# A change to a kernel

A Trainium2 kernel in raw Bass. Each change is traced through the code before it is run; then its result is given, and at the end why.

## The inputs

From the reference program:

~~~python
D_MODEL = 1024
BATCH = 1
SEQ = 1024
DEPTH = 1
GRID_W = 64
CTX_LEN = 256
D_MIX = D_MODEL
D_MLSTM = D_MIX // 2
D_CONV = D_MIX - D_MLSTM
M_HEADS = 4
V_DIM = D_MLSTM // M_HEADS
QK_DIM = V_DIM // 2
D_QK = M_HEADS * QK_DIM
N_GATES = 4 * M_HEADS
CHUNK = 128
CONV_WIDTH = 31
N_EXPERTS = 64
TOP_K = 8
D_EXPERT = D_MODEL // 4
D_SHARED = D_EXPERT
ROUTE_SCALE = 2.5
EXPERT_BLOCK = 128
EPS = 1e-6
IN_SPLITS = (D_QK, 2 * D_QK, 2 * D_QK + D_MLSTM, 2 * D_QK + 2 * D_MLSTM,
             2 * D_QK + 2 * D_MLSTM + N_GATES, 2 * D_QK + 2 * D_MLSTM + N_GATES + D_CONV)
D_IN = 2 * D_QK + 2 * D_MLSTM + N_GATES + 2 * D_CONV
CHUNK_2 = 64
LEFT_CHUNKS = 8
BAND = LEFT_CHUNKS + 1
ATTN_HEADS = 8
HEAD_DIM = 64
D_ATTN = ATTN_HEADS * HEAD_DIM
MAX_REL = 256
REL_FUTURE = CHUNK_2 - 1
N_REL = REL_FUTURE + MAX_REL + 1
D_SSM = D_MODEL // 2
SSM_GROUP = 16
SSM_GROUPS = D_SSM // SSM_GROUP
SSM_STATE = 64
STEP_MIN = 0.001
STEP_MAX = 0.1
N_BRANCH = 2
N_GROUPS = 4
TOP_K_2 = 2
def setup_inputs(seed=0):
    out = dict(first_inputs(seed))
    for name, value in second_inputs(seed + 1).items():
        if name != "x":
            out[name + "_2"] = value
    return out
def setup_inputs(seed=0):
    import zlib
    import numpy as np
    out = dict(_drawn_inputs(seed))
    spreads = {}
    factors = {'conv_ln_b': 2.819,
     'mix_norm_gain_2': 3.657,
     'b_gate_2': 8.0,
     'q_gain_2': 8.0,
     'k_gain_2': 5.985,
     'rel_bias_2': 5.44,
     'ssm_lambda_re_2': 64.0,
     'ssm_log_step_2': 18.887,
     'ssm_b_re_2': 31.728,
     'ssm_b_im_2': 24.624,
     'ssm_c_re_2': 28.848,
     'ssm_c_im_2': 24.952,
     'b_glu_2': 23.275,
     'group_bias_2': 46.705,
     'expert_bias_2': 33.413,
     'ssm_lambda_im_2': 6.289,
     'ffn_norm_gain_2': 4.721}
    for name, (base, spread) in spreads.items():
        noise = np.random.default_rng([zlib.crc32(name.encode()), seed]).standard_normal(out[name].shape)
        drawn = base * np.exp(spread * noise) if base else spread * noise
        out[name] = jnp.asarray(drawn.astype(out[name].dtype))
    for name, factor in factors.items():
        out[name] = (out[name] * factor).astype(out[name].dtype)
    return out
~~~

## The kernel

This version passes the check below. Parts that the changes do not touch are left out, as marked.

~~~python
import math
from contextlib import ExitStack
import concourse.bass as bass
from concourse import mybir
F32 = mybir.dt.float32
F32R = mybir.dt.float32r
I32 = mybir.dt.int32
ACT = mybir.ActivationFunctionType
ALU = mybir.AluOpType
AX_X = mybir.AxisListType.X
P = 128
D = 1024
KD = D // P
T = 1024
NT = T // P
# ... lines 16 to 35 left out
class Chain:
    def __init__(self, nc, name):
        self.sem, self.n = nc.alloc_semaphore(name), 0
    def then(self, ins):
        self.n += 1
        return ins.then_inc(self.sem, 1)
    def wait(self, eng):
        eng.wait_ge(self.sem, self.n)
    def link(self, eng, ins):
        self.then(ins)
        self.wait(eng)
# ... lines 47 to 50 left out
    s.nc, s.A, s.out = nc, A, out
    sb = lambda name, shape, dt=F32: nc.alloc_sbuf_tensor(name, shape, dt)
    s.psum = nc.alloc_psum_tensor("psum", [P, 8 * 512], F32)
    s.bank = [s.psum[:, i * 512:(i + 1) * 512] for i in range(8)]
    s.ident = sb("ident", [P, P])
    s.ones = sb("ones", [P, P])
# ... lines 57 to 80 left out
def sem(s, name):
    s.sems.append(s.nc.alloc_semaphore(name))
    return s.sems[-1]
# ... lines 84 to 87 left out
def here(s):
# ... lines 89 to 91 left out
class Opening:
    def __init__(self, s):
# ... lines 94 to 103 left out
        self.landed = [sem(s, f"norm_landed{i}") for i in range(n)]
# ... lines 105 to 114 left out
        return self.s.x[:, i, :] if i < NT else self.s.ctx_tok[:, i - NT, :]
    def piece(self, i):
        return slice(32 * i, 32 * i + 2)
# ... lines 118 to 128 stand in the diff
        sp.wait_ge(self.ada_done, 1)
        for t in range(NC):
            sp.dma_start(s.ctx_tok[:, t, :], A["ctx"][0, t * P:(t + 1) * P, :]).then_inc(self.landed[NT + t], 16)
        s.mixer_weights.load(sp, 1, C_QK, "qk")
    def constants(self, pool):
        s, c = self.s, self.s.pool_c
        c.then(pool.memset(s.ident[:, :], 0.0))
        c.then(pool.memset(s.ones[:, :], 1.0))
        c.then(pool.memset(s.tri_le[:, :], 1.0))
        c.then(pool.memset(s.tri_ge[:, :], 1.0))
        c.wait(pool)
        pool.affine_select(out=s.ident[:, :], in_=s.ident[:, :], compare_op=ALU.not_equal, fill=1.0,
                           base=0, pattern=[[-1, P]], channel_multiplier=1).then_inc(self.consts_set, 1)
        pool.affine_select(out=s.tri_le[:, :], in_=s.tri_le[:, :], compare_op=ALU.is_ge, fill=0.0,
                           base=0, pattern=[[1, P]], channel_multiplier=-1).then_inc(self.consts_set, 1)
        pool.affine_select(out=s.tri_ge[:, :], in_=s.tri_ge[:, :], compare_op=ALU.is_ge, fill=0.0,
                           base=0, pattern=[[-1, P]], channel_multiplier=1).then_inc(self.consts_set, 1)
# ... lines 146 to 198 left out
    def squares_act(self, act, part):
        for i in self.PARTS[part][1::2]:
            act.wait_ge(self.landed[i], 16)
            if i >= 2:
                act.wait_ge(self.summed_a, i // 2)
            act.activation(self.sq[:, 0, :], self.tile(i), ACT.Square, accum_out=self.ss[:, i:i + 1]).then_inc(self.summed_a, 1)
    def squares_dve(self, dve, part):
        for i in self.PARTS[part][0::2]:
            dve.wait_ge(self.landed[i], 16)
            if i >= 2:
                dve.wait_ge(self.summed_v, i // 2)
            dve.scalar_tensor_tensor(self.sq[:, 1, :], self.tile(i), 1.0, self.tile(i), ALU.mult, ALU.mult,
                                     accum_out=self.ss[:, i:i + 1]).then_inc(self.summed_v, 1)
    def columns(self, ap, part):
        return ap[:, self.PARTS[part].start:self.PARTS[part].stop]
    def inverse(self, dve, part):
        half = self.PARTS[part].stop // 2
        dve.wait_ge(self.summed_a, half)
        dve.wait_ge(self.summed_v, half)
        ss = self.columns(self.ss, part)
        self.s.dve_c.link(dve, dve.tensor_scalar(ss, ss, 1.0 / D, EPS, ALU.mult, ALU.add))
        dve.reciprocal(ss, ss).then_inc(self.inverted, 1)
    def root(self, act, part):
        act.wait_ge(self.inverted, part + 1)
        act.activation(self.columns(self.rs, part), self.columns(self.ss, part), ACT.Sqrt).then_inc(self.rooted, 1)
    def scale_dve(self, dve, part):
        dve.wait_ge(self.rooted, part + 1)
        for i in self.PARTS[part][0::2]:
            dve.tensor_scalar(self.tile(i), self.tile(i), self.rs[:, i:i + 1], None, ALU.mult).then_inc(self.scaled_v, 1)
    def scale_act(self, act, part):
        act.wait_ge(self.rooted, part + 1)
        for i in self.PARTS[part][1::2]:
            act.activation(self.tile(i), self.tile(i), ACT.Copy, scale=self.rs[:, i:i + 1]).then_inc(self.scaled_a, 1)
    def scalar_first(self, act):
        s, A, v1, v2 = self.s, self.s.A, self.v1, self.v2
# ... lines 234 to 250 left out
        for r, n in ((16, "q_gain_2"), (17, "k_gain_2")):
            for h in range(2):
                vec(v2[r:r + 1, h * 64:h * 64 + 64], A[n])
# ... lines 254 to 266 stand in the diff
        self.scale_act(act, 1)
    def vector_first(self, dve):
        s, c = self.s, self.s.dve_c
        dve.wait_ge(self.consts_set, 3)
        dve.wait_ge(self.vecs_turned, 1)
# ... lines 272 to 282 stand in the diff
            to = split(s.mod[:, i])
            got = s.bank[1][:, 32:64].rearrange("p (m i h j) -> p i h m j", i=2, h=2, j=2)[:, i]
            column = lambda v: split(s.vec[:, v:v + KD].rearrange("p (m o) -> p m o", o=1).to_broadcast([P, KD, 2]))
# ... lines 286 to 293 stand in the diff
        self.scale_dve(dve, 1)
class LaterSections:
    TILES, KH = 8, KD // 2
    def __init__(self, s, at, slots, products, part, gain_row):
        self.s, self.at, self.slots, self.products, self.part, self.gain_row = s, at, slots, products, part, gain_row
# ... lines 299 to 302 left out
    def load(self, pool):
        A, s = self.s.A, self.s
        src = A["w_ada"][0].rearrange("(h k p) n -> h p k n", p=P, h=2)
        for h in range(2):
            c0 = (2 + 3 * h) * D
            pool.dma_start(s.gpost[:, h, :], A["b_ada"][0:1, c0:c0 + D].to_broadcast([P, D])).then_inc(self.rows_in, 16)
        n_gain = 0
        for q in range(2 * self.TILES):
# ... lines 311 to 318 left out
            if kh == 0 and (2 + j // 2) % 3 == 2:
# ... lines 320 to 322 left out
                pool.dma_start(self.gain_row[:, j % 2, :], A[name][0:1, (j % 2) * 512:(j % 2) * 512 + 512].to_broadcast([P, 512])).then_inc(self.gain_in[j % 2], 16)
# ... lines 324 to 326 left out
    def multiply(self, act, q):
# ... lines 328 to 337 left out
        act.sem_inc(self.ada_used, 1)
    def add(self, pool, q):
        j, kh = divmod(q, 2)
        to = self.part[:, j % 2, :]
        if kh == 0 and j >= 2:
            pool.wait_ge(self.tile_done, self.at[j - 2] + 1)
        for k in range(self.KH):
            n = self.KH * q + k
            pool.wait_ge(self.product_ready, n + 1)
            if kh == 0 and k == 0:
                pool.tensor_copy(to, self.products[:, n % 2, :]).then_inc(self.added, 1)
            else:
                pool.wait_ge(self.added, n)
                pool.tensor_tensor(to, to, self.products[:, n % 2, :], ALU.add).then_inc(self.added, 1)
# ... lines 352 to 359 left out
    def finish(self, dve, j, bank):
# ... lines 361 to 369 left out
        else:
            col = lambda v: s.vec[:, v + 4 * half:v + 4 * half + 4]
# ... lines 372 to 375 left out
        dve.sem_inc(self.finished, 1)
def project_plan():
    gab = lambda m, between=(): [("gb", m, 0), ("ga", m, 0), *between, ("gb", m, 1), ("ga", m, 1)]
    last = [entry for i, part in enumerate((("gb", 3, 0), ("ga", 3, 0), ("gb", 3, 1), ("ga", 3, 1))) for entry in (part, ("gate", i, 0))]
# ... lines 380 to 389 left out
def stage_project(s):
    nc, A = s.nc, s.A
    plan = project_plan()
    by_act = ("kt", "gb", "turn_a")
    place = []
# ... lines 395 to 397 left out
        place.append(count[kind in by_act])
# ... lines 399 to 404 left out
    with nc.sbuf_tensor("b_gt", [P, 2, N_GT], F32) as b_gt:
        weights, ring, w_ready = s.mixer_weights, s.mixer_weights.ring, s.mixer_weights.ready
# ... lines 407 to 414 left out
        with nc.Block() as block, nc.sbuf_tensor("w_gt", [P, KD, N_GT], F32) as w_gt, \
                nc.sbuf_tensor("ada_part", [P, 2, 512], F32) as part, \
# ... lines 417 to 657 left out
        c.link(act, act.activation(AB, AB, ACT.Exp, scale=-1.0))
# ... lines 659 to 721 left out
    def load(self, sp, slot, c0, name, to=0, n=512):
# ... lines 723 to 734 left out
    sb = lambda name, shape: s.mixer.enter_context(nc.sbuf_tensor(name, shape, F32))
# ... lines 736 to 742 left out
    s.E, s.EM, s.MX, s.EI, s.EN, s.WS, s.EA = (sb(n, [P, STEPS, 2, H1]) for n in ("E", "EM", "MX", "EI", "EN", "WS", "EA"))
# ... lines 744 to 747 left out
    s.lists = MaximaLists(s)
# ... lines 749 to 754 left out
        sb = lambda name, shape: s.mixer.enter_context(s.nc.sbuf_tensor(name, shape, F32))
# ... lines 756 to 775 left out
        R = lambda ap: ap.bitcast(F32R)
# ... lines 777 to 818 left out
        sb = lambda n, shape: stack.enter_context(nc.sbuf_tensor(n, shape, F32))
# ... lines 820 to 822 left out
        R = lambda ap: ap.bitcast(F32R)
# ... lines 824 to 970 left out
                def weights(v):
                    k = pairs[P0 + v][2]
                    dve.wait_ge(exp_ready, 2 * (v + 1))
                    dve.wait_ge(scores_done, v + 1)
                    if v >= 2:
                        dve.wait_ge(num_done, v - 1)
                    dve.tensor_tensor(pt[:, v % 2, :, :], both(0)[:, :, 0:P], decay[:, v // 2 % 2, 2 * k:2 * k + 2, :],
                                      ALU.mult).then_inc(pt_ready, 1)
# ... lines 979 to 1081 left out
        place = lambda n, shape, to: nc.alloc_sbuf_tensor_at(f"{name}_{n}", shape, F32, offset=to)
# ... lines 1083 to 1090 left out
        self.landed = [nc.alloc_semaphore(f"{name}_w_in{i}") for i in range(early)] + [None] * (KD // 2 - early)
        self.first_cut, self.first_ready = nc.alloc_semaphore(f"{name}_first_cut"), nc.alloc_semaphore(f"{name}_first_ready")
    R = staticmethod(lambda ap: ap.bitcast(F32R))
# ... lines 1094 to 1117 left out
class OutNorm:
    LAG = 2
    def __init__(self, s, name, stack, src_T, src_low, weights, x_src, gain, shift, rows_to, keep, router, src_high=None, post=None, bias_src=None, y=None):
        self.s, self.src_T, self.src_low, self.weights, self.x_src = s, src_T, src_low, weights, x_src
        self.columns = (gain, shift) if shift else (gain,)
        self.shift, self.rows_to, self.keep, self.router, self.bias_src = shift, rows_to, keep, router, bias_src
        nc = s.nc
        sb = lambda n, shape, dt=F32: stack.enter_context(nc.sbuf_tensor(f"{name}_{n}", shape, dt))
# ... lines 1126 to 1159 left out
    R = staticmethod(lambda ap: ap.bitcast(F32R))
# ... lines 1161 to 1190 left out
        for part in range(3):
# ... lines 1192 to 1198 left out
        R = self.R
# ... lines 1200 to 1286 left out
        s, R = self.s, self.R
# ... lines 1288 to 1302 left out
        def root(sums, inverted, rooted, t):
            act.wait_ge(inverted, t + 1)
            act.activation(sums[:, t:t + 1], sums[:, t:t + 1], ACT.Sqrt).then_inc(rooted, 1)
# ... lines 1306 to 1360 left out
    def add(self, eng, t):
        if t < 2:
            eng.wait_ge(self.x_in, 16 * NT)
        eng.wait_ge(self.y_scaled, t + 1)
        x = self.s.x[:, t, :]
        eng.tensor_tensor(x, x, self.y[:, t % self.SLOTS, :], ALU.add).then_inc(self.added[t % 2], 1)
# ... lines 1367 to 1383 left out
    def inverse(self, dve, sums, summed, inverted, t):
        one = sums[:, t:t + 1]
        dve.wait_ge(summed, t + 1)
        self.s.dve_c.link(dve, dve.tensor_scalar(one, one, 1.0 / D, EPS, ALU.mult, ALU.add))
        dve.reciprocal(one, one).then_inc(inverted, 1)
# ... lines 1389 to 1465 left out
class Moe:
    def __init__(self, s, name, E, K, F, direct, acc=None, second=None):
        self.name, self.E, self.K, self.F = name, E, K, F
        self.NB = T * K // P + E
# ... lines 1470 to 1504 left out
        self.ig_set, self.ig_seen = sem(s, f"{name}_ig_set"), sem(s, f"{name}_ig_seen")
# ... lines 1506 to 1516 left out
        for part in (self.GATE, self.UP):
# ... lines 1518 to 1522 left out
    def cut_low(self, dve, e, r, i):
        part = (self.GATE, self.UP, self.DOWN)[i]
        at = r * 6144 + part.start
        hi = self.high_down[:, r * 2048:(r + 1) * 2048] if i == 2 else self.high[:, (r % 2) * 4096 + part.start:(r % 2) * 4096 + part.stop]
        if i == 2:
            dve.wait_ge(self.w_high_down, e + 1)
        else:
            dve.wait_ge(self.w_high, 2 * e + i + 1)
        dve.tensor_tensor(self.low[:, at:at + 2048].bitcast(F32R), self.raw[r][:, part], hi, ALU.subtract).then_inc(self.w_low, 1)
# ... lines 1532 to 1534 left out
    def place(self, dve, g, turns):
# ... lines 1536 to 1540 left out
    def place_first(self, dve):
        dve.wait_ge(self.gathered[0], 16)
        dve.tensor_copy(self.xg[:, :], self.landing[:, 0:D]).then_inc(self.moved, 1)
# ... lines 1544 to 1551 left out
    def take_low(self, dve, g, i):
        dve.wait_ge(self.xh_ready, 2 * g + i + 1)
        k = slice(4 * i, 4 * i + 4)
        dve.tensor_tensor(self.xg_low[:, k, :].bitcast(F32R), self.bx[i].rearrange("p (k n) -> p k n", k=4), self.xg_high[:, k, :], ALU.subtract).then_inc(self.xl_ready, 1)
# ... lines 1556 to 1558 left out
        for part, src in zip((self.GATE, self.UP), self.sources):
# ... lines 1560 to 1566 left out
class FirstWeights:
# ... lines 1568 to 1571 left out
        self.s, self.x_src, self.landed, self.x_landed = s, x_src, [sem(s, f"w2_first_in{h}") for h in range(2)], sem(s, "x2_in")
        self.cut, self.split = sem(s, "w2_first_cut"), sem(s, "w2_first_split")
        self.sums_in = [s.nc.alloc_semaphore(f"sums_in{t}") for t in range(self.SUMS)]
    def place(self, at):
# ... lines 1576 to 1585 left out
    def cut_low(self, dve, h):
        dve.wait_ge(self.cut, h + 1)
        half = slice(4 * h, 4 * h + 4)
        dve.tensor_tensor(self.low[:, half, :].bitcast(F32R), self.raw[:, half, :], self.high[:, half, :], ALU.subtract).then_inc(self.split, 1)
# ... lines 1590 to 1602 left out
    def wait(self, sp):
        for h in range(2):
            sp.wait_ge(self.landed[h], 16)
        sp.wait_ge(self.x_landed, 16 * self.TILES)
class Router1:
# ... lines 1608 to 1612 left out
        self.s, self.mo, E = s, mo, mo.E
        flat = s.x[:, 0, :]
        self.gate, self.mask = (flat[:, i * NT * E:(i + 1) * NT * E].rearrange("p (t e) -> p t e", e=E) for i in range(2))
        self.w_in, self.logits_done, self.scored = sem(s, "r_w_in"), sem(s, "r_logits_done"), sem(s, "r_scored")
        self.shared = Shared(s, mo)
    def hold(self, stack):
        E = self.mo.E
        sb = lambda n, shape: stack.enter_context(self.s.nc.sbuf_tensor(n, shape, F32))
# ... lines 1621 to 1624 left out
    def load(self, sp):
        A = self.s.A
        sp.dma_start(self.w[:, :, :], A["w_router"][0].rearrange("(p k) e -> p k e", p=P)).then_inc(self.w_in, 16)
        sp.dma_start(self.b[:, :], A["b_router"][0:1, :].to_broadcast([P, self.mo.E])).then_inc(self.w_in, 16)
# ... lines 1629 to 1644 left out
        s, E = self.s, self.mo.E
# ... lines 1646 to 1653 left out
        s, E, H = self.s, self.mo.E, self.HALF
# ... lines 1655 to 1661 left out
    def choose(self, dve, t):
        c = self.s.dve_c
        c.link(dve, dve.tensor_tensor(self.biased[:, t, :], self.score[:, t, :], self.b[:, :], ALU.add))
        c.link(dve, dve.max(self.top[:, t, :], self.biased[:, t, :]))
        c.then(dve.match_replace(out=self.rest[:, t, :], in_to_replace=self.top[:, t, :], in_values=self.biased[:, t, :], imm_value=NEG))
# ... lines 1667 to 1673 left out
    def finish(self, dve):
# ... lines 1675 to 1678 left out
        c.wait(dve)
# ... lines 1680 to 1685 left out
        c.wait(dve)
def dispatch_programs(s, mo, gate, mask, start, idx, row_w, side=None):
    nc = s.nc
    E, K, NB, name = mo.E, mo.K, mo.NB, mo.name
    TL, ND = mo.listed, mo.direct
    ROUND = 12582912.0
    TC = 16 // K
    R, CHUNKS = TC * K, ND // TC
    F = lambda ap: ap.bitcast(F32R)
    with ExitStack() as stack:
        sb = lambda n, shape, dt=F32: stack.enter_context(nc.sbuf_tensor(f"{name}_{n}", shape, dt))
        key, blocks, before = sb("key", [P, NT, E]), sb("blocks", [P, E]), sb("before", [P, NT + 1, E])
        ends, base, keys = sb("ends", [P, E + 1]), sb("base", [P, E]), sb("keys", [P, NT, 8])
        tok_i, col_i = sb("tok_i", [P, NT], I32), sb("col_i", [P, P], I32)
        tok, col = sb("tok", [P, NT]), sb("col", [P, P])
        place, of_block = sb("place", [P, R]), sb("of_block", [P, R])
# ... lines 1702 to 1707 stand in the diff
            keys_ready, empty_ready, table_set, scattered, read_back = (
                sem(s, f"{name}_{x}") for x in ("keys_ready", "empty_ready", "table_set", "scattered", "read_back"))
        ranks_done, direct_ready, direct_used, turned, iotas, idx_set, blank = (
            sem(s, f"{name}_{x}") for x in ("ranks_done", "direct_ready", "direct_used", "tab_turned", "iotas", "idx_set", "blank"))
        lists = s.bank[0][:, 0:3 * NB]
        def gpsimd(pool):
            pool.iota(tok_i[:, :], pattern=[[P, NT]], base=0, channel_multiplier=1).then_inc(iotas, 1)
            pool.iota(col_i[:, :], pattern=[[1, P]], base=0, channel_multiplier=0).then_inc(iotas, 1)
            if TL:
                pool.iota(empty_i[:, :], pattern=[[0, P]], base=T, channel_multiplier=0).then_inc(iotas, 1)
                pool.wait_ge(table_set, 16)
                for t in range(TL):
                    pool.wait_ge(keys_ready, t + 1)
                    for k in range(K):
                        pool.indirect_dma_start(mo.table, bass.IndirectOffsetOnAxis(ap=dest[:, t, k:k + 1], axis=0),
                                                pair[:, t, k, :], None, bounds_check=NB * P - 1).then_inc(scattered, 16)
            pool.wait_ge(idx_set, 1)
# ... lines 1725 to 1728 left out
        def sync(sp):
            if TL:
                sp.wait_ge(empty_ready, 1)
                sp.dma_start(mo.table.rearrange("(b s) c -> b (s c)", s=P),
                             empty[0:NB, :, :].rearrange("b s c -> b (s c)")).then_inc(table_set, 16)
            for e in range(2):
                mo.load(sp, e, e)
            if side:
                side.store(sp, 0, NT // 2)
            if TL:
                sp.wait_ge(scattered, 16 * TL * K)
                sp.dma_start(back[0:NB, :, :].rearrange("b s c -> b (s c)"),
                             mo.table.rearrange("(b s) c -> b (s c)", s=P)).then_inc(read_back, 16)
            if side:
                side.store(sp, NT // 2, NT)
            sp.wait_ge(mo.moved, 1)
            for e in (2, 3):
                mo.load(sp, e, e)
        def tensor(pe):
            def add(q):
                pe.wait_ge(direct_ready, q + 1)
                for j in range(R):
                    last = pe.matmul(lists, F(here[:, j, :]), F(value[:, j, :, :].rearrange("p c b -> p (c b)")),
# ... lines 1752 to 1758 stand in the diff
                    if i == 3:
                        add(0)
# ... lines 1761 to 1767 stand in the diff
                side.down(pe, side.HALF, side.EARLY)
            if TL:
                pe.wait_ge(read_back, 16)
                for n, c in enumerate((0, 2)):
                    last = pe.matmul(lists[:, n * NB:(n + 1) * NB], back[0:NB, :, c], s.ident[0:NB, 0:NB], start=False, stop=(n == 1))
                last.then_inc(turned, 1)
            if side:
                side.down(pe, side.EARLY, 2 * NT - 2)
# ... lines 1776 to 1779 left out
        def scalar(act):
# ... lines 1781 to 1784 left out
            if side:
                side.scalar(act)
                for i in range(side.HALF):
                    side.move_act(act, i)
                act.wait_ge(direct_ready, CHUNKS)
            mo.cut_high(act, 0, 0)
            mo.cut_high_down(act, 0, 0)
            if not side:
                mo.cut_high(act, 1, 0)
            mo.cut_high_down(act, 1, 0)
            if side:
                for i in range(side.EARLY, 2 * NT - 2):
# ... lines 1797 to 1802 stand in the diff
        def vector(dve):
            c = s.dve_c
            over_k = lambda x: x.rearrange("p t (o e) -> p t o e", o=1).to_broadcast([P, TC, K, E])
            along = lambda x, n: x.rearrange("p (j o) -> p j o", o=1).to_broadcast([P, R, n])
            columns = lambda n: col[:, 0:n].rearrange("p (o n) -> p o n", o=1).to_broadcast([P, R, n])
            by_tile = found[:, :, :].rearrange("p (t k) e -> p t k e", k=K)
            def direct(q):
                tiles = slice(TL + q * TC, TL + (q + 1) * TC)
                for t in range(tiles.start, tiles.stop):
                    c.then(dve.max(keys[:, t, :], key[:, t, :]))
                c.wait(dve)
# ... lines 1814 to 1825 left out
                if q:
                    dve.wait_ge(direct_used, q)
# ... lines 1828 to 1831 left out
                c.wait(dve)
                dve.tensor_tensor(F(here[:, :, :]), columns(P), along(place[:, :], P), ALU.is_equal).then_inc(direct_ready, 1)
            dve.wait_ge(iotas, 3 if TL else 2)
            if TL:
                c.then(dve.memset(empty[:, :, 0], float(T)))
                c.then(dve.memset(empty[:, :, 2], 0.0))
                for part in range(2):
                    for k in range(K):
                        c.then(dve.tensor_copy(pair[:, :, k, part], tok_i[:, 0:TL]))
                c.wait(dve)
# ... lines 1842 to 1862 stand in the diff
                c.then(dve.tensor_scalar(dest[:, t, :], keys[:, t, 0:K], -1.0, None, ALU.add))
                for k in range(K):
                    c.link(dve, dve.scalar_tensor_tensor(hit[:, :], key[:, t, :], keys[:, t, k:k + 1], gate[:, t, :],
                                                         ALU.is_equal, ALU.mult, accum_out=pair[:, t, k, 2:3]))
# ... lines 1867 to 1872 stand in the diff
                    side.multiply(dve, 2 + q)
            if side:
                for i in range(side.HALF, side.EARLY):
                    side.move(dve, i)
                mo.cut_low(dve, 0, 0, 0)
                dve.wait_ge(turned, 1)
            else:
                mo.cut_low(dve, 0, 0, 0)
                dve.wait_ge(direct_used, CHUNKS)
# ... lines 1882 to 1886 left out
            dve.sem_inc(idx_set, 1)
            c.then(dve.tensor_tensor(row_w[:, 2:NB + 2], lists[:, 2 * NB:3 * NB], row_w[:, 2:NB + 2], ALU.add))
            c.wait(dve)
            dve.wait_ge(mo.ig_set, 2)
# ... lines 1891 to 1897 left out
def expert_programs(s, mo, start, idx, row_w):
    nc = s.nc
    E, F, NB, name = mo.E, mo.F, mo.NB, mo.name
    KF = F // P
    R = lambda ap: ap.bitcast(F32R)
    with ExitStack() as stack:
        sb = lambda n, shape, dt=F32: stack.enter_context(nc.sbuf_tensor(f"{name}_{n}", shape, dt))
# ... lines 1905 to 1938 left out
        def sync(sp):
# ... lines 1940 to 1946 left out
            if mo.follow:
# ... lines 1948 to 1953 left out
                mo.follow.wait(sp)
# ... lines 1955 to 1958 left out
        def gpsimd(pool):
            def free_y(q, n):
                if n is not None:
                    pool.wait_ge(added[q], 16 * n)
                pool.sem_inc(y_free, 1)
# ... lines 1964 to 2122 left out
def stage_mixture(s, mo, gate, mask, start, idx, row_w, side=None):
    with ExitStack() as routing:
        if side:
            side.hold(routing)
        lists = dispatch_programs(s, mo, gate, mask, start, idx, row_w, side)
    blocks = expert_programs(s, mo, start, idx, row_w)
# ... lines 2129 to 2149 left out
class Shared:
# ... lines 2151 to 2154 left out
        self.s, self.mo = s, mo
# ... lines 2156 to 2166 left out
        A = self.s.A
# ... lines 2168 to 2222 left out
    def place(self, i):
# ... lines 2224 to 2227 left out
        to, bank = self.place(i)
# ... lines 2229 to 2234 left out
        to, bank = self.place(i)
# ... lines 2236 to 2238 left out
def ffn1(s):
    nc, A = s.nc, s.A
    mo = Moe(s, "moe1", E1, TOP1, F1, 4, second=s.second_sum)
    gain, shift = (lambda k: s.mod[:, 3, k, 0:1]), (lambda k: s.mod[:, 2, k, 0:1])
    x_kept = nc.dram_tensor("x1_kept", (T, D), F32, kind="Internal").ap()
    mo.follow = s.first_weights = FirstWeights(s, x_kept)
    router = Router1(s, mo)
    mo.first_rows = router.shared
    stage_out(s, "out_1", router, src_T=s.hT, src_low=s.hT_cut, weights=s.out_weights, x_src=A["x"][0], gain=gain, shift=shift, rows_to=mo.rows,
              keep=x_kept, post=0, bias_src=A["b_out"][0:1, :])
    with ExitStack() as tables:
        tab = lambda name, shape, dt: tables.enter_context(nc.sbuf_tensor(name, shape, dt))
        start = tab("start1", [P, mo.E + 1], I32)
        idx = tab("idx1", [P, mo.NB + 5], I32)
        row_w = tab("row_w1", [P, mo.NB + 2], F32)
# ... lines 2254 to 2272 left out
ROUND = 12582912.0
# ... lines 2274 to 2307 left out
        sb = lambda name, shape: stack.enter_context(s.nc.sbuf_tensor(name, shape, F32))
# ... lines 2309 to 2334 left out
    def add(self, dve, o, a, b):
        self.s.dve_c.link(dve, dve.tensor_tensor(o, a, b, ALU.add))
# ... lines 2337 to 2355 left out
        part = lambda i, g, n: tmp[:, i, 0:g * n].rearrange("p (g n) -> p g n", g=g)
# ... lines 2357 to 2375 left out
        A = self.s.A
# ... lines 2377 to 2380 left out
        A = self.s.A
# ... lines 2382 to 2433 left out
        for part in TWO_PI:
# ... lines 2435 to 2484 left out
class BlockEntry:
    Y = 4
    def __init__(self, s, stack, acc, keep, qk_T, qk_at, v_tok, wide_at, ssm, bias):
# ... lines 2488 to 2493 left out
        self.ring = stack.enter_context(nc.sbuf_tensor("w2_ring", [P, 2, KD, 512], F32))
# ... lines 2495 to 2509 left out
        self.sums = stack.enter_context(nc.sbuf_tensor("entry_sums", [P, 2, NT], F32))
# ... lines 2511 to 2524 left out
    R = staticmethod(lambda ap: ap.bitcast(F32R))
# ... lines 2526 to 2535 left out
        s, A = self.s, self.s.A
# ... lines 2537 to 2577 left out
        s, R = self.s, self.R
# ... lines 2579 to 2627 left out
    def add(self, eng, t):
        if t >= FirstWeights.TILES:
            eng.wait_ge(self.x_in[t], 16)
        eng.wait_ge(self.y_scaled, t + 1)
        x = self.s.x[:, t, :]
        eng.tensor_tensor(x, x, self.slot(t), ALU.add).then_inc(self.added, 1)
# ... lines 2634 to 2646 left out
        s, R, sums = self.s, self.R, self.sums
# ... lines 2648 to 2654 left out
        def root(which, t, inverted, rooted):
            act.wait_ge(inverted, t + 1)
            one = sums[:, which, t:t + 1]
            act.activation(one, one, ACT.Sqrt).then_inc(rooted, 1)
# ... lines 2659 to 2714 left out
        s, R, sums, ssm = self.s, self.R, self.sums, self.ssm
        c = s.dve_c
        def inverse(which, t, summed, inverted):
            one = sums[:, which, t:t + 1]
            dve.wait_ge(summed, t + 2 - which)
            c.link(dve, dve.tensor_scalar(one, one, 1.0 / D, EPS, ALU.mult, ALU.add))
            dve.reciprocal(one, one).then_inc(inverted, 1)
# ... lines 2722 to 2857 left out
        sb = lambda name, shape: stack.enter_context(s.nc.sbuf_tensor(name, shape, F32))
# ... lines 2859 to 3040 left out
        sb = lambda name, shape: ctx.enter_context(nc.sbuf_tensor(name, shape, F32))
# ... lines 3042 to 3054 left out
    nc, A = s.nc, s.A
    q = t["parameters"]
    V, EC, ES, PW, BB = q.V, q.EC, q.ES, q.PW, q.BB
    WT, TM, MG, R, SP, U, UT = (t[n] for n in ("WT", "TM", "MG", "R", "SP", "U", "UT"))
# ... lines 3059 to 3068 left out
    part = ((room[0], spare[0], room[2], spare[1]), room)
# ... lines 3070 to 3371 left out
        sb = lambda name, shape: ctx.enter_context(nc.sbuf_tensor(name, shape, F32))
# ... lines 3373 to 3375 left out
        t["R"] = sb("ssm_R", [P, 2, 2, GG // 2, NCH])
        stage_ssm(s, t, yT, br)
class Branches:
    HALF = T // 2
    def __init__(self, s, yaT, yaT_at, ysT, at):
        nc, A = s.nc, s.A
# ... lines 3382 to 3384 left out
        place = lambda name, shape, skip: nc.alloc_sbuf_tensor_at(name, shape, F32, offset=at + skip)
# ... lines 3386 to 3397 left out
    nc, A, HALF = s.nc, s.A, Branches.HALF
    UNITS = 2 * KD
    R = lambda ap: ap.bitcast(F32R)
# ... lines 3401 to 3544 left out
class Router2:
# ... lines 3546 to 3549 left out
        self.s, self.mo, self.gate, self.mask, self.gain = s, mo, gate, mask, gain
# ... lines 3551 to 3554 left out
        sb = lambda n, shape: stack.enter_context(self.s.nc.sbuf_tensor(n, shape, F32))
# ... lines 3556 to 3560 left out
    def load(self, sp):
        A, w, b, NL, w_in = self.s.A, self.w, self.b, self.NL, self.w_in
        sp.dma_start(w[:, :, 0:NG2], A["w_group_router_2"][0].rearrange("(k p) e -> p k e", p=P)).then_inc(w_in, 16)
        sp.dma_start(w[:, :, NG2:NL], A["w_expert_router_2"][0].rearrange("(k p) e -> p k e", p=P)).then_inc(w_in, 16)
        sp.dma_start(b[:, 0:NG2], A["group_bias_2"].to_broadcast([P, NG2])).then_inc(w_in, 16)
        sp.dma_start(b[:, NG2:NL], A["expert_bias_2"].to_broadcast([P, E2])).then_inc(w_in, 16)
# ... lines 3567 to 3570 left out
    def place(self, t):
        return self.s.bank[7 if t in range(*self.BATCHES[7]) else 6][:, t * self.NL:(t + 1) * self.NL]
# ... lines 3573 to 3600 left out
    def choose(self, dve, first, end, last):
        s, NL, n = self.s, self.NL, end - first
        tiles = slice(first, end)
        lg, pg, rest, top, find, gm, eg, off, el, gate, mask = (
            x[:, tiles, :] for x in (self.lg, self.pg, self.rest, self.top, self.find, self.gm, self.eg, self.off, self.el, self.gate, self.mask))
        c = s.dve_c
        L = lambda ins: c.link(dve, ins)
        dve.wait_ge(self.logits_done, end)
        for t in range(first, end):
            dve.wait_ge(self.out.x_rooted, t + 1)
            L(dve.scalar_tensor_tensor(self.lg[:, t, :], self.place(t), self.out.sums[:, t:t + 1], self.b[:, :], ALU.mult, ALU.add))
        if first == 0:
            dve.sem_inc(self.first_taken, 1)
        L(dve.tensor_copy(pg[:, :, 0:NG2], lg[:, :, 0:NG2]))
        for t in range(first, end):
            L(dve.max(self.top[:, t, :], self.pg[:, t, :]))
        L(dve.tensor_copy(find[:, :, 0:1], top[:, :, 0:1]))
        for t in range(first, end):
            L(dve.match_replace(out=self.rest[:, t, :], in_to_replace=self.find[:, t, :], in_values=self.pg[:, t, :], imm_value=BIG))
        L(dve.tensor_tensor(gm, rest[:, :, 0:NG2], pg[:, :, 0:NG2], ALU.not_equal))
        L(dve.tensor_tensor(eg, lg[:, :, 0:NG2], top[:, :, 0:1].to_broadcast([P, n, NG2]), ALU.subtract))
        if last:
            dve.sem_inc(self.to_exp, 1)
        L(dve.tensor_scalar(off, gm, -1.0, BIG, ALU.add, ALU.mult))
        spread = lambda x: x.rearrange("p t (g o) -> p t g o", o=1).to_broadcast([P, n, NG2, EPG])
        grouped = el.rearrange("p t (g e) -> p t g e", g=NG2)
        L(dve.tensor_tensor(grouped, lg[:, :, NG2:NL].rearrange("p t (g e) -> p t g e", g=NG2), spread(gm), ALU.mult))
        L(dve.tensor_tensor(grouped, grouped, spread(off), ALU.add))
        for t in range(first, end):
            L(dve.max(self.top[:, t, :], self.el[:, t, :]))
        L(dve.tensor_copy(find[:, :, 0:TOP2], top[:, :, 0:TOP2]))
        for t in range(first, end):
            L(dve.match_replace(out=self.rest[:, t, :], in_to_replace=self.find[:, t, :], in_values=self.el[:, t, :], imm_value=BIG))
        L(dve.tensor_tensor(mask, rest, el, ALU.not_equal))
        L(dve.tensor_tensor(mask.rearrange("p t (g e) -> p (t g) e", g=NG2), mask.rearrange("p t (g e) -> p (t g) e", g=NG2),
                            gm.rearrange("p t (g o) -> p (t g) o", o=1).to_broadcast([P, n * NG2, EPG]), ALU.mult))
        L(dve.tensor_tensor(gate, el, top[:, :, 0:1].to_broadcast([P, n, E2]), ALU.subtract))
# ... lines 3638 to 3647 stand in the diff
        L(dve.tensor_reduce(sums[:, 1, :], eg[:, :, :], AX_X, ALU.add))
        L(dve.tensor_tensor(sums[:, 2, :], sums[:, 0, :], sums[:, 1, :], ALU.mult))
        L(dve.reciprocal(sums[:, 0, :], sums[:, 2, :]))
        L(dve.tensor_tensor(gate[:, :, :], gate[:, :, :], one(sums[:, 0, :], E2), ALU.mult))
def ffn2(s, merged, yaT, mT, mT_cut, x_kept):
    nc, A = s.nc, s.A
    mo = Moe(s, "moe2", E2, TOP2, F2, NT, acc=s.out[0])
    v = VEC["ffn_norm_gain_2"]
    gain = lambda k: s.vec[:, v + k:v + k + 1]
    gate, mask = (s.gpost[:, 0, i * NT * E2:(i + 1) * NT * E2].rearrange("p (t e) -> p t e", t=NT) for i in range(2))
# ... lines 3658 to 3660 left out
    with ExitStack() as tables:
        tab = lambda name, shape, dt: tables.enter_context(nc.sbuf_tensor(name, shape, dt))
        start = tab("start2", [P, mo.E + 1], I32)
        idx = tab("idx2", [P, mo.NB + 5], I32)
        row_w = tab("row_w2", [P, mo.NB + 2], F32)
# ... lines 3666 to 3668 left out
    nc, A = s.nc, s.A
# ... lines 3670 to 3711 left out
~~~

## The check

Each version is built for the chip and then run in the instruction-level simulator with its race detector on. The run must end, and the outputs must be finite and agree with the reference within bounds. A version can fail by a data race, a semaphore race, a deadlock, NaN or inf, wrong values, a read of memory that it has not written, or a refusal by the build. The simulator fills memory that was never written with NaN and refuses most reads of bytes that still belong to an earlier tile. The race detector takes semaphore waits and drains, with what follows from them, as order. Queue order serves between TensorE's matmuls and transposes, except in the row-tile case below; on another engine it does not order a compute instruction's write after an earlier compute instruction's read, whatever the distance. It also counts as data races, when nothing orders them, two engines on one PSUM bank and 32-partition quadrant, reads included; two matmuls from different row tiles of one tiling mode into one bank and quadrant; and two Pool instructions in which different Q7 cores both read or both write the same 16 partitions, the cores being counted from each operand's start partition. A wait on an engine's compute instruction covers its earlier compute instructions. Most reads of SBUF or PSUM bytes last written under another tensor's name are refused, padding included.

## Change 1, to the kernel above

~~~diff
--- before.py
+++ after.py
@@ -118,11 +118,11 @@
     def sync_first(self, sp):
         s, A = self.s, self.s.A
         w_src = A["w_ada"][0].rearrange("(k p) (s n) -> s p k n", p=P, n=D)
+        for t in range(NT // 2):
+            sp.dma_start(s.x[:, t, :], A["x"][0, t * P:(t + 1) * P, :]).then_inc(self.landed[t], 16)
         for k in range(0, KD, 2):
             for i in range(2):
                 sp.dma_start(self.wada[:, i, k:k + 2], w_src[i][:, k:k + 2]).then_inc(self.wada_in[k // 2], 16)
-        for t in range(NT // 2):
-            sp.dma_start(s.x[:, t, :], A["x"][0, t * P:(t + 1) * P, :]).then_inc(self.landed[t], 16)
         s.mixer_weights.load_gates(sp, 0)
         for t in range(NT // 2, NT):
             sp.dma_start(s.x[:, t, :], A["x"][0, t * P:(t + 1) * P, :]).then_inc(self.landed[t], 16)
@@ -254,13 +254,13 @@
         vec(self.v3[:, :], A["conv_w"][0].rearrange("w (m p) -> (w m) p", p=P))
         act.wait_ge(self.consts_set, 1)
         act.activation(self.rs[:, 0:1], s.ident[:, 0:1], ACT.Sqrt)
+        self.squares_act(act, 0)
+        self.root(act, 0)
+        self.scale_act(act, 0)
         act.wait_ge(self.rows_set, 1)
         act.wait_ge(self.ada_done, 1)
         for i in range(2, 4):
             act.activation(self.rows[self.piece(i), :], s.bank[2 + i][self.piece(i), :], ACT.Copy).then_inc(self.rows_moved, 1)
-        self.squares_act(act, 0)
-        self.root(act, 0)
-        self.scale_act(act, 0)
     def scalar_later(self, act):
         self.squares_act(act, 1)
         self.root(act, 1)
@@ -272,11 +272,13 @@
         c.then(dve.tensor_copy(s.vec[:, :], s.bank[0][:, 0:P]))
         c.then(dve.tensor_copy(s.convw[:, :], s.bank[0][:, 256:256 + TAPS * KC]))
         c.link(dve, dve.tensor_copy(s.vec2[:, :], s.bank[0][:, 128:146]))
+        self.squares_dve(dve, 0)
+        self.inverse(dve, 0)
+        self.scale_dve(dve, 0)
         dve.wait_ge(self.rows_set, 1)
         dve.wait_ge(self.ada_done, 1)
         for i in range(2):
             dve.tensor_copy(self.rows[self.piece(i), :], s.bank[2 + i][self.piece(i), :]).then_inc(self.rows_moved, 1)
-        self.squares_dve(dve, 0)
         dve.wait_ge(self.ada_turned, 1)
         split = lambda ap: ap.rearrange("p (h m) j -> p h m j", h=2)
         for i in range(2):
@@ -286,8 +288,6 @@
             c.link(dve, dve.tensor_tensor(to, got, column(8 * i), ALU.add))
         last = dve.scalar_tensor_tensor(to, to, 1.0, column(VEC["g_pre_mix"]), ALU.add, ALU.mult)
         last.then_inc(self.mod_set, 1)
-        self.inverse(dve, 0)
-        self.scale_dve(dve, 0)
     def vector_later(self, dve):
         self.squares_dve(dve, 1)
         self.inverse(dve, 1)
@@ -1702,6 +1702,9 @@
         weight, weight_high, weight_low = sb("weight", [P, R]), sb("weight_high", [P, R]), sb("weight_low", [P, R])
         found, value = sb("found", [P, R, E]), sb("value", [P, R, 3, NB])
         here, in_block = sb("here", [P, R, P]), sb("in_block", [P, R, NB])
+        within, upto = sb("within", [P, E * NT]), sb("upto", [P, E * NT])
+        QUARTERS = 4
+        numbers_done, weights_set = sem(s, f"{name}_numbers_done"), sem(s, f"{name}_weights_set")
         if TL:
             dest, pair, hit = sb("dest", [P, TL, K], I32), sb("pair", [P, TL, K, 3]), sb("hit", [P, E])
             empty_i, empty, back = sb("empty_i", [P, P], I32), sb("empty", [P, P, 3]), sb("back", [P, P, 3])
@@ -1752,7 +1755,7 @@
                                      start=(q == 0 and j == 0), stop=(q == CHUNKS - 1 and j == R - 1 and not TL))
                 last.then_inc(direct_used, 1)
             pe.matmul(s.bank[0][:, 0:NT * E], s.tri_le[:, :], mask[:, :, :].rearrange("p t e -> p (t e)"), start=True, stop=True)
-            pe.matmul(s.bank[1][:, 0:NT * E], s.ones[:, :], mask[:, :, :].rearrange("p t e -> p (t e)"), start=True, stop=True).then_inc(ranks_done, 1)
+            pe.matmul(s.bank[1][:, 0:NT * E].rearrange("p (e t) -> p e t", t=NT), s.ones[:, :], mask[:, :, :].rearrange("p t e -> p e t"), start=True, stop=True).then_inc(ranks_done, 1)
             if side:
                 for i in range(1, 4):
                     side.gate_up(pe, i, 0)
@@ -1761,7 +1764,16 @@
                     side.gate_up(pe, i, 1)
                 side.down(pe, 0, side.HALF)
             else:
-                add(0)
+                for j in range(R):
+                    if j % (R // QUARTERS) == 0:
+                        pe.wait_ge(direct_ready, j // (R // QUARTERS) + 1)
+                    last = pe.matmul(lists[:, 0:NB], F(here[:, j, :]), F(value[:, j, 0, :]), start=(j == 0), stop=(j == R - 1))
+                last.then_inc(numbers_done, 1)
+                pe.wait_ge(direct_ready, QUARTERS + 1)
+                for j in range(R):
+                    last = pe.matmul(s.bank[1][:, 0:2 * NB], F(here[:, j, :]), F(value[:, j, 1:3, :].rearrange("p c b -> p (c b)")),
+                                     start=(j == 0), stop=(j == R - 1))
+                last.then_inc(direct_used, 1)
             for q in range(1, CHUNKS):
                 add(q)
             if side:
@@ -1797,6 +1809,8 @@
                     side.move_act(act, i)
             for i in range(2):
                 mo.take_high(act, 0, i)
+            if not side:
+                act.wait_ge(weights_set, 1)
             if side:
                 for i in range(2 * NT - 2, 2 * NT):
                     side.move_act(act, i)
@@ -1842,21 +1856,27 @@
                 dve.tensor_copy(empty[:, :, 1], empty_i[:, :]).then_inc(empty_ready, 1)
             c.then(dve.tensor_scalar(tok[:, :], tok_i[:, :], -float(T), None, ALU.add))
             c.then(dve.tensor_copy(col[:, :], col_i[:, :]))
+            c.link(dve, dve.memset(within[:, :], 1.0))
+            c.then(dve.memset(within.rearrange("p (e t) -> p e t", t=NT)[:, :, 0:1], 0.0))
+            c.then(dve.memset(ends[:, 0:1], 0.0))
+            if not side:
+                c.then(dve.memset(idx[:, 0:2], T))
+                c.then(dve.memset(idx[:, NB + 2:NB + 5], T))
+                c.then(dve.memset(row_w[:, 0:2], 0.0))
+                c.wait(dve)
+                s.route_finish(dve)
             dve.wait_ge(ranks_done, 1)
-            c.then(dve.memset(ends[:, 0:1], 0.0))
-            c.then(dve.memset(blocks[:, :], 1.0))
-            c.then(dve.memset(before[:, 0, :], 0.0))
-            c.link(dve, dve.tensor_copy(before[:, 1:NT + 1, :], s.bank[1][:, 0:NT * E].rearrange("p (t e) -> p t e", t=NT)))
-            for t in range(2, NT + 1):
-                c.link(dve, dve.tensor_tensor(before[:, t, :], before[:, t, :], before[:, t - 1, :], ALU.add))
-            for j in range(1, NT):
-                c.link(dve, dve.scalar_tensor_tensor(blocks[:, :], before[:, NT, :], float(j * P), blocks[:, :], ALU.is_gt, ALU.add))
+            c.link(dve, dve.tensor_tensor_scan(upto[:, :], within[:, :], s.bank[1][:, 0:NT * E], 0.0, ALU.mult, ALU.add))
+            c.link(dve, dve.tensor_scalar(blocks[:, :], upto.rearrange("p (e t) -> p t e", t=NT)[:, NT - 1, :], (P - 1) / 2.0, 1.0 / P, ALU.add, ALU.mult))
+            c.link(dve, dve.tensor_scalar(blocks[:, :], blocks[:, :], ROUND, None, ALU.add))
+            c.link(dve, dve.tensor_scalar(blocks[:, :], blocks[:, :], -ROUND, 1.0, ALU.add, ALU.max))
             c.link(dve, dve.tensor_tensor_scan(ends[:, 1:E + 1], s.ones[:, 0:E], blocks[:, :], 0.0, ALU.mult, ALU.add))
             c.then(dve.tensor_copy(start[:, :], ends[:, :]))
             c.link(dve, dve.tensor_scalar(base[:, :], ends[:, 0:E], float(P), None, ALU.mult))
             all_tiles = [P, NT, E]
-            c.link(dve, dve.tensor_tensor(before[:, 0:NT, :], before[:, 0:NT, :], base[:, :].rearrange("p (o e) -> p o e", o=1).to_broadcast(all_tiles), ALU.add))
+            c.link(dve, dve.tensor_tensor(before[:, 0:NT, :], upto.rearrange("p (e t) -> p t e", t=NT), base[:, :].rearrange("p (o e) -> p o e", o=1).to_broadcast(all_tiles), ALU.add))
             c.link(dve, dve.tensor_tensor(key[:, :, :], s.bank[0][:, 0:NT * E].rearrange("p (t e) -> p t e", t=NT), before[:, 0:NT, :], ALU.add))
+            c.link(dve, dve.tensor_tensor(key[:, :, :], key[:, :, :], s.bank[1][:, 0:NT * E].rearrange("p (e t) -> p t e", t=NT), ALU.subtract))
             c.link(dve, dve.tensor_tensor(key[:, :, :], key[:, :, :], mask[:, :, :], ALU.mult))
             for t in range(TL):
                 c.link(dve, dve.max(keys[:, t, :], key[:, t, :]))
@@ -1867,6 +1887,51 @@
                 dve.sem_inc(keys_ready, 1)
                 if t % 2 == 1:
                     side.multiply(dve, t // 2)
+            def numbers():
+                for t in range(NT):
+                    c.then(dve.max(keys[:, t, :], key[:, t, :]))
+                c.wait(dve)
+                c.link(dve, dve.tensor_scalar(place[:, :].rearrange("p (t k) -> p t k", k=K), keys[:, :, 0:K], -1.0, None, ALU.add))
+                c.link(dve, dve.tensor_scalar(of_block[:, :], place[:, :], -63.5, 1.0 / P, ALU.add, ALU.mult))
+                c.link(dve, dve.tensor_scalar(of_block[:, :], of_block[:, :], ROUND, None, ALU.add))
+                c.link(dve, dve.tensor_scalar(of_block[:, :], of_block[:, :], -ROUND, None, ALU.add))
+                c.then(dve.scalar_tensor_tensor(place[:, :], of_block[:, :], -float(P), place[:, :], ALU.mult, ALU.add))
+                c.link(dve, dve.tensor_tensor(in_block[:, :, :], columns(NB), along(of_block[:, :], NB), ALU.is_equal))
+                c.link(dve, dve.tensor_tensor(F(value[:, :, 0, :].rearrange("p (t k) b -> p t k b", k=K)), in_block[:, :, :].rearrange("p (t k) b -> p t k b", k=K),
+                                              tok[:, :].rearrange("p (t o u) -> p t o u", o=1, u=1).to_broadcast([P, TC, K, NB]), ALU.mult))
+                n = R // QUARTERS
+                for q in range(QUARTERS):
+                    part = slice(q * n, (q + 1) * n)
+                    dve.tensor_tensor(F(here[:, part, :]), col[:, :].rearrange("p (o n) -> p o n", o=1).to_broadcast([P, n, P]),
+                                      place[:, part].rearrange("p (j o) -> p j o", o=1).to_broadcast([P, n, P]), ALU.is_equal).then_inc(direct_ready, 1)
+            def weights():
+                c.link(dve, dve.tensor_tensor(by_tile, over_k(key[:, :, :]), keys[:, :, 0:K].rearrange("p t (k o) -> p t k o", o=1).to_broadcast([P, TC, K, E]),
+                                              ALU.is_equal))
+                c.link(dve, dve.tensor_tensor(by_tile, by_tile, over_k(gate[:, :, :]), ALU.mult))
+                c.link(dve, dve.tensor_reduce(weight[:, :], found[:, :, :], AX_X, ALU.add))
+                c.link(dve, dve.tensor_copy(F(weight_high[:, :]), weight[:, :]))
+                c.link(dve, dve.tensor_tensor(weight_low[:, :], weight[:, :], weight_high[:, :], ALU.subtract))
+                c.then(dve.tensor_tensor(F(value[:, :, 1, :]), in_block[:, :, :], along(weight_high[:, :], NB), ALU.mult))
+                c.link(dve, dve.tensor_tensor(F(value[:, :, 2, :]), in_block[:, :, :], along(weight_low[:, :], NB), ALU.mult))
+                dve.sem_inc(direct_ready, 1)
+            if not side:
+                numbers()
+                dve.wait_ge(numbers_done, 1)
+                c.link(dve, dve.tensor_scalar(idx[:, 2:NB + 2], lists[:, 0:NB], float(T), None, ALU.add))
+                dve.sem_inc(idx_set, 1)
+                weights()
+                dve.wait_ge(mo.ig_set, 2)
+                mo.cut_low(dve, 0, 0, 0)
+                mo.place_first(dve)
+                mo.cut_low(dve, 0, 0, 1)
+                for i in range(2):
+                    mo.take_low(dve, 0, i)
+                dve.wait_ge(direct_used, 1)
+                c.link(dve, dve.tensor_copy(row_w[:, 2:NB + 2], s.bank[1][:, 0:NB]))
+                c.then(dve.tensor_tensor(row_w[:, 2:NB + 2], s.bank[1][:, NB:2 * NB], row_w[:, 2:NB + 2], ALU.add))
+                c.wait(dve)
+                dve.sem_inc(weights_set, 1)
+                return
             for q in range(CHUNKS):
                 direct(q)
                 if side:
@@ -3638,10 +3703,13 @@
         if last:
             dve.sem_inc(self.to_exp, 1)
     def finish(self, dve):
+        s = self.s
+        self.choose(dve, NT - 2, NT, True)
+        s.route_finish = self.shares
+    def shares(self, dve):
         s, gate, mask, eg, sums = self.s, self.gate, self.mask, self.eg, self.sums
         one = lambda x, n: x.rearrange("p (t o) -> p t o", o=1).to_broadcast([P, NT, n])
         L = lambda ins: s.dve_c.link(dve, ins)
-        self.choose(dve, NT - 2, NT, True)
         dve.wait_ge(self.exped, 2)
         L(dve.tensor_tensor(gate[:, :, :], gate[:, :, :], mask[:, :, :], ALU.mult))
         L(dve.tensor_reduce(sums[:, 0, :], gate[:, :, :], AX_X, ALU.add))
~~~

### Trace

1. Hunks in order.
 - Opening, SP: x tiles 0..3 are loaded before `wada` (`landed`, `wada_in`).
 - Opening, ACT: squares, root and scale of part 0 move ahead of the copies out of banks 4 and 5.
 - Opening, DVE: squares, inverse and scale of part 0 move ahead of the copies out of banks 2 and 3 and of the `mod` arithmetic on bank 1.
 - Dispatch buffers: `within` and `upto` `[P, E*NT]`, semaphores `numbers_done` and `weights_set`.
 - PE ranks: bank 1 is now laid out (e t).
 - PE without side: numbers go into bank 0 in quarters, weights into bank 1.
 - ACT without side: a wait on `weights_set`.
 - DVE: the per-tile prefix chain becomes one scan over `upto`; without side, `idx`/`row_w` memsets and `s.route_finish`.
 - DVE: `numbers()` and `weights()`, with an early return.
 - Router2: `finish` splits off `shares`, called later.

2. Opening, can it block? DVE `inverse` waits `summed_a` and `summed_v` at `half`; `root` waits `inverted`; `scale_dve` waits `rooted`. ACT reaches `squares_act` after `consts_set`. SP issues tiles 0..3, `wada`, the gates and tiles 4..7 before its printed wait on `ada_done`. None of these waits leads back to `rows_moved`, so no cycle shows.

3. Opening, order of bytes. `ss` is written by ACT and DVE, and `inverse` waits for both. The warm-up write `self.rs[:, 0:1]` precedes `root`; DVE's wait on `summed_a` covers the earlier ACT write, and ACT's wait on `inverted` carries that back. Scaling overwrites tiles read by the squares, and `rooted` follows from both sums.

4. At least one implication is lost. `scaled_v` used to come after DVE's read of `bank[1][:, 32:64]`, and now comes before it. Whether PE writes that bank after waiting only for `scaled_v` stands in left-out lines, so this stays open.

5. Rank layout. Output `"p (e t) -> p e t"` and moving operand `"p t e -> p e t"` walk alike; for moe1, NT*E = 8*64 = 512 columns, one bank. The scan computes `within*state + count`, with `within` meant to be 0 at t = 0 of every expert and 1 elsewhere.

6. Block counts: (n + 63.5)/128 rounded, at least 1. n = 0 gives 0.496, so 0 and then 1; n = 128 gives 1.496, so 1; n = 129 gives 1.504, so 2. These agree with the removed comparison loop. The inclusive `upto` is corrected by `key - bank[1]`, so the keys agree too. Each of these instructions has at most one PSUM tensor input, which VectorE allows.

7. Who orders `within` before the scan? The lines are:
 - `c.link(dve, dve.memset(within[:, :], 1.0))`
 - `c.then(dve.memset(within.rearrange(...)[:, :, 0:1], 0.0))`
 - `c.then(dve.memset(ends[:, 0:1], 0.0))`
 - `if not side:` ... `c.wait(dve)` and `s.route_finish(dve)`
 - `dve.wait_ge(ranks_done, 1)`
 - `c.link(dve, dve.tensor_tensor_scan(upto[:, :], within[:, :], ...))`
 
 With the chain at n after the first link, the two `then` calls raise the expected count to n+2. `link` is `then` followed by `wait`, so the scan's own wait stands after the scan.

8. Without side (moe2) the `c.wait` closes this. With side (moe1; the TL loop calls `side.multiply`, and `mo.first_rows = router.shared` gives the side object) the branch is skipped. Between the zeroing memset and the scan stands only the wait on `ranks_done`.

9. Does `ranks_done` carry order from the memset? It is incremented by PE's bank 1 matmul, whose operands are `s.ones` and `mask`; neither is produced by those memsets. The earlier PE lines of the side case may hold other waits, but the printed memset increments only the `dve_c` semaphore, and its value is awaited on DVE by `Chain.wait`. Nothing printed takes it to PE.

10. Could DVE queue order serve? The check grants queue order to TensorE only. The Trainium skill on VectorE says the pipeline drain between operations is no fence for a same-engine read-after-write, and that a semaphore is needed, although one intervening operation was measured to remove the stale read. Here `ends` is memset in between, so the silicon value may be right, but the detector takes only waits and drains as order. The removed code had a `c.link` of the `tensor_copy` between its `c.then` memsets and their first readers; that wait went with the block. The scan's read of the 64 zeroed elements of `within` is therefore unordered with their write.

11. `ends[:, 0:1]` is read only after several links, so it closes.

12. moe2 dispatch: direct = 8 gives TL = 0, K = 2, TC = 8, R = 16, CHUNKS = 1. Quarters of 4 raise `direct_ready` to 1..4, and `weights()` raises it to 5 after a link; PE waits 1, 2, 3, 4, then 5. `lists` is read after `numbers_done`, and PE then works in bank 1. `direct_used` reaches 1 before DVE's wait. These counts match.

13. `row_w` is now read from bank 1 after `take_low`. Which banks `bx` and the expert matmuls occupy is left out, so that stays open.

14. `shares` reads `eg` and writes `sums` in the dispatch stage. They are named through `stack.enter_context`; whether that stack still holds them, or which names reuse their bytes, is not printed. This is a possible refusal of a read, and it lies later than moe1.

15. Weighing: the counts, block arithmetic and matmul layout hold. The certain fault on printed lines is the scan in moe1 reading `within` with no wait after the strided memset; it is met on every schedule and before the moe2 questions. The opening's bank 1 question, if real, would also be a race. The forecast is a data race in the first mixture's dispatch, on `within`.

Verdict before the run: it fails with a data race (chance of passing: 9 in 100).

### Result

The version failed with a data race.

~~~text
RaceCondition: Single-core race (core 0)
READ(moe1_within) without proper synchronization with prior op WRITE(moe1_within) which is DVE instruction #747, but this READ is only synchronized with DVE instructions through #746.
Prior Instruction I-7457 : DVE Memset wait:S[dve_own]>=404 out=[dt.float32@moe1_within_set:[[512, 128], [8, 64]]] mode=Const constant=0  update:S[dve_own]++1
Current Instruction I-7460 : DVE TensorScalarPtr wait:S[moe1_ranks_done]>=1 out=[dt.float32@moe1_upto_set:[[512, 128], [1, 512]]] in=[dt.float32@moe1_within_set:[[512, 128], [1, 512]], 0, dt.float32@psum_set+512:[[4096, 128], [1, 512]]] op0=AluOpType.mult reverse0=False op1=AluOpType.add reverse1=False apply_transpose=False is_tensor_scalar_addr=False is_scalar_tensor_tensor=True is_tensor_tensor_scan=True negate_second_output=False  update:S[dve_own]++1
~~~

## Trying a fix

Steps 7 to 10 found this fault. WRITE #747 is the strided zeroing memset of `moe1_within` ([8, 64]); its wait at 404 covers only the fill, #746. The scan waits only on `moe1_ranks_done`. One link on the `ends` memset supplies the missing chain wait on both paths.

~~~diff
--- before.py
+++ after.py
@@ -1859,5 +1859,5 @@
             c.link(dve, dve.memset(within[:, :], 1.0))
             c.then(dve.memset(within.rearrange("p (e t) -> p e t", t=NT)[:, :, 0:1], 0.0))
-            c.then(dve.memset(ends[:, 0:1], 0.0))
+            c.link(dve, dve.memset(ends[:, 0:1], 0.0))
             if not side:
                 c.then(dve.memset(idx[:, 0:2], T))
~~~

The link makes DVE wait for both memsets before the scan, with or without `side`. It adds no increment, so every later count stays, and it waits only for DVE's own earlier work. What remains is what this race may have hidden: the later read of bank 1 in moe1, and the names `shares` reads in moe2. Those rest on left-out lines, so a pass is likelier than not, without certainty. Chance of passing: 66 in 100.

The patched version failed with a data race.

~~~text
RaceCondition: Single-core race (core 0)
WRITE(moe2_raw2) without proper synchronization with prior op READ(moe2_value) which is PE instruction #9493, but this WRITE is only synchronized with PE instructions through #9492. The current op is SDMA packets on HWDGE queue of SP (qSPDynamicHW) engines 0,1,2,3,4,5,6,7,8,9,10,11,12,13,14,15 (#463 on engine 0).
Prior Instruction I-16136 :  PE Matmult wait:S[moe2_direct_ready]>=5 out=[dt.float32@psum_set+512:[[4096, 128], [1, 64]]] in=[dt.float32r@moe2_value_set+32:[[1536, 128], [1, 64]], dt.float32r@moe2_here_set:[[2048, 128], [1, 128]]] start_tensor_calc=True stop_tensor_calc=False tile_size=(128, 128) tile_position=(0, 0) 
[cut]
~~~

### A second try, on top of the first

The first fault is gone: moe1 no longer stops the check, and a race that it hid shows in moe2. The WRITE is SP's load into `moe2_raw2`; the READ, PE #9493, is the weight matmul at j = 0: offset 32 in `moe2_value` is part 1 with NB = 32, written to bank 1 after `direct_ready` 5. The message is cut after it. `sync` loads experts 2 and 3 after `mo.moved` reaches 1, so `raw2` likely reuses bytes of `value`. Before the change `place_first` likely followed DVE's wait on `direct_used`; the early-return path puts it before that wait. `moved` now covers the number matmuls, not the weight ones. SP needs `direct_used` at CHUNKS itself; waiting there leaves `place_first` early, as the change intends.

~~~diff
--- before.py
+++ after.py
@@ -1746,4 +1746,5 @@
                 side.store(sp, NT // 2, NT)
             sp.wait_ge(mo.moved, 1)
+            sp.wait_ge(direct_used, CHUNKS)
             for e in (2, 3):
                 mo.load(sp, e, e)
~~~

`direct_used` rises on the last weight matmul, so the wait covers every PE read of `value` and `here`, while `moved` still covers DVE's work. In moe2 CHUNKS is 1 and one increment comes; in moe1 `add` gives one per chunk. PE needs no load of expert 2 or 3 first, so no cycle shows. Pool's or ACT's early writes over dispatch bytes and bank use by `bx` rest on left-out lines and may still fail. Chance of passing: 62 in 100.

The patched version passed the check.

The run confirms both waits together; neither hunk was run alone to a pass, and the patched version was not run on a chip. The patch cures both faults. It gives up one overlap in moe2: SP may no longer load experts 2 and 3 while PE's weight matmuls are pending. The first forecast called the remaining risks matters of left-out lines, yet the early `mo.place_first` and SP's wait on `mo.moved` are printed. `c.wait(dve)` before the scan would also serve.

## Why change 1 failed

The deciding rule comes from the check: on DVE only a semaphore wait or a drain orders a read after a write. Before the change, a `c.link` on the `tensor_copy` into `before` followed the memsets issued with `c.then` and waited for all of them.

The second run adds a rule for bytes that a load reuses: the load must be ordered after every reader, and a semaphore raised by DVE carries only the PE work that DVE had waited for, directly or through another engine. When the change moved `mo.place_first` ahead of DVE's wait on `direct_used`, `mo.moved` stopped standing for the weight matmuls. The old place of `mo.place_first` and the placement of `raw2` are in left-out lines: the first is inferred from the printed lines around it, and the message shows that `raw2` reuses bytes of `value`.

On a chip (not run) the harm of the read of `within` is unclear: the Trainium skill on VectorE measures stale same-engine reads without a semaphore, yet also that one intervening DVE operation removed them, and the `ends` memset intervenes here.

The trace in hindsight. The forecast of the trace was right, and steps 7 to 10 decided it. The block arithmetic recounts: 63.5/128 = 0.496, 191.5/128 = 1.496, 192.5/128 = 1.504.

The trace missed one lost order, which the second run reported: step 12 matched the counts of `direct_used` without asking what SP's wait on `mo.moved` still covers once `mo.place_first` stands before DVE's wait on `direct_used`.

Steps 4, 13 and 14 left doubts resting on unprinted lines: bank 1 after `scaled_v`, the banks behind `bx`, and the storage of `eg` and `sums`. The patched version keeps the printed lines behind them and passed, which settles them for this check only. Step 12's TL = 0 also relied on how `mo.listed` is formed, which is not printed.

To carry over. When a rewrite adds writes counted with `then` and puts the wait for them inside a branch, follow the path that skips the branch and find before the first read a drain or a wait that covers the write. The wait may be on that same counter or on a semaphore raised by a later compute instruction of the writing engine; a wait on another engine's semaphore helps only if that engine's work was itself ordered after the write. When it moves a signal ahead of a wait, ask of each listener which work the signal no longer covers.
